# A change to a kernel

A Trainium2 kernel in Tile. Each change is traced through the code before it is run; then its result is given, and at the end why.

## The inputs

From the reference program:

~~~python
D_MODEL = 2048
BATCH = 1
SEQ = 2048
DEPTH = 1
DEC_BATCH = 8
DEC_SEQ = 8
PAST_LEN = 16384
PAGE_SIZE = 128
D_MIX = D_MODEL
LRU_WIDTH = D_MIX // 2
LRU_HEADS = 8
LRU_HEAD_DIM = LRU_WIDTH // LRU_HEADS
LRU_C = 8.0
CONV_WIDTH = 4
SGU_WIDTH = D_MIX - LRU_WIDTH
SGU_HEADS = 8
SGU_HEAD_DIM = SGU_WIDTH // SGU_HEADS
CHUNK = 128
PROJ_WIDTH = 2 * LRU_WIDTH + 3 * SGU_WIDTH
EPS = 1e-6
kernel_name = "hymba_rglru_chunk_sgu_decode_step"
_drawn_inputs = setup_inputs
def setup_inputs(seed: int = 0) -> dict:
    key = jax.random.key(seed)
    ks = jax.random.split(key, 20)
    f32 = jnp.float32
    a_c = jax.random.uniform(ks[9], (DEPTH, LRU_WIDTH), f32, 0.9, 0.999)
    a = a_c ** (1.0 / LRU_C)
    lam = jnp.log(a) - jnp.log1p(-a)
    return {
        "x_prompt": jax.random.normal(ks[0], (BATCH, SEQ, D_MODEL), f32),
        "x_sample": jax.random.normal(ks[1], (DEC_BATCH, DEC_SEQ, D_MODEL), f32),
        "state_rglru_conv": jax.random.normal(ks[2], (DEPTH, DEC_BATCH, CONV_WIDTH - 1, LRU_WIDTH), f32),
        "state_rglru_h": 0.5 * jax.random.normal(ks[3], (DEPTH, DEC_BATCH, LRU_WIDTH), f32),
        "pre_norm_g": 1.0 + 0.02 * jax.random.normal(ks[4], (DEPTH, D_MODEL), f32),
        "post_norm_g": 1.0 + 0.02 * jax.random.normal(ks[5], (DEPTH, D_MODEL), f32),
        "w_in": jax.random.normal(ks[6], (DEPTH, D_MODEL, PROJ_WIDTH), f32) * D_MODEL ** -0.5,
        "conv_w": jax.random.normal(ks[7], (DEPTH, CONV_WIDTH, LRU_WIDTH), f32) * CONV_WIDTH ** -0.5,
        "conv_b": 0.01 * jax.random.normal(ks[8], (DEPTH, LRU_WIDTH), f32),
        "w_rgate": jax.random.normal(ks[10], (DEPTH, LRU_HEADS, LRU_HEAD_DIM, LRU_HEAD_DIM), f32) * LRU_HEAD_DIM ** -0.5,
        "b_rgate": 0.01 * jax.random.normal(ks[11], (DEPTH, LRU_HEADS, LRU_HEAD_DIM), f32),
        "w_igate": jax.random.normal(ks[12], (DEPTH, LRU_HEADS, LRU_HEAD_DIM, LRU_HEAD_DIM), f32) * LRU_HEAD_DIM ** -0.5,
        "b_igate": 0.01 * jax.random.normal(ks[13], (DEPTH, LRU_HEADS, LRU_HEAD_DIM), f32),
        "lru_lambda": lam,
        "sgu_norm_g": 1.0 + 0.02 * jax.random.normal(ks[14], (DEPTH, SGU_WIDTH), f32),
        "w_spatial": jax.random.normal(ks[15], (DEPTH, SGU_HEADS, CHUNK, CHUNK), f32) * CHUNK ** -0.5,
        "b_spatial": 1.0 + 0.02 * jax.random.normal(ks[16], (DEPTH, SGU_HEADS, CHUNK), f32),
        "w_out": jax.random.normal(ks[17], (DEPTH, D_MIX, D_MODEL), f32) * D_MIX ** -0.5,
    }
def setup_inputs(seed=0):
    import zlib
    import numpy as np
    out = dict(_drawn_inputs(seed))
    spreads = {}
    factors = {'post_norm_g': 10.944,
     'b_rgate': 22.653,
     'b_igate': 8.0,
     'sgu_norm_g': 8.181,
     'b_spatial': 14.913}
    for name, (base, spread) in spreads.items():
        noise = np.random.default_rng([zlib.crc32(name.encode()), seed]).standard_normal(out[name].shape)
        drawn = base * np.exp(spread * noise) if base else spread * noise
        out[name] = __import__('jax').numpy.asarray(drawn.astype(out[name].dtype))
    for name, factor in factors.items():
        out[name] = (out[name] * factor).astype(out[name].dtype)
    return out
~~~

## The kernel

This version passes the check below. Parts that the changes do not touch are left out, as marked.

~~~python
from collections import defaultdict
from contextlib import ExitStack
import concourse.bass as bass
import concourse.tile as tile
from concourse import mybir
from concourse.masks import make_identity
from concourse._compat import with_exitstack
F32 = mybir.dt.float32
F32R = mybir.dt.float32r
AF = mybir.ActivationFunctionType
ALU = mybir.AluOpType
AX = mybir.AxisListType
P = 128
D = 2048
KT = D // P
NH = 8
EPS = 1e-6
PROMPT = 2048
NS = 8
LS = 8
SAMP = NS * LS
TP = 512
TH = TP // 2
NG = PROMPT // TP
# ... lines 25 to 27 left out
HALF = KT // 2
Q = 512
W = 1024
DW = 516
CUTS = [slice(0, 256), slice(256, 512), slice(512, 1024)]
HOIST = 50
SPREAD = (2, 5, 8, 11)
LOOK = 3
LOADS = 6
C_PRE, C_POST, C_CW, C_CB, C_BR, C_BI, C_LAM, C_SG = 0, 16, 32, 64, 72, 80, 88, 96
C_N = 104
PROD = ["B11", "P4", "B21", "P2", "P1", "P3", "B22"]
ACTS = ["A11", "A22", "A12", "E", "D1", "D3", "F"]
@with_exitstack
def hybrid_layer(ctx: ExitStack, tc: tile.TileContext, a):
    nc = tc.nc
    PSUM = bass.MemoryType.PSUM
    cp = ctx.enter_context(tc.tile_pool(name="cp", bufs=1))
    wp = ctx.enter_context(tc.tile_pool(name="wp", bufs=3))
    mp = ctx.enter_context(tc.tile_pool(name="mp", bufs=2))
    dp = ctx.enter_context(tc.tile_pool(name="dp", bufs=13))
    hp = ctx.enter_context(tc.tile_pool(name="hp", bufs=1, space=bass.MemoryType.DRAM))
    ps_g = ctx.enter_context(tc.tile_pool(name="ps_g", bufs=6, space=PSUM))
    ps_a = ctx.enter_context(tc.tile_pool(name="ps_a", bufs=2, space=PSUM))
    first = ExitStack()
    zp = first.enter_context(tc.tile_pool(name="zp", bufs=KT))
    gp = first.enter_context(tc.tile_pool(name="gp", bufs=1))
    bp = first.enter_context(tc.tile_pool(name="bp", bufs=14))
    def blk(name, dt=F32):
        return bp.tile([P, T0 + 3], dt, tag="blk", name=name)
    def dbl(name, dt=F32):
        return dp.tile([P, 2, DW], dt, tag="dbl", name=name)
    def flat(t, n):
        return t.rearrange("p a c -> p (a c)")[:, :n]
    def aux(name):
        return ps_a.tile([P, 512], F32, tag="ax", name=name)
    def bank(name):
        return ps_g.tile([P, 512], F32, tag="gm", name=name)
    cv = cp.tile([P, C_N], F32, name="cv")
    nc.sync.dma_start(cv, a["cvec"])
    ident = cp.tile([P, P], F32, name="ident")
    ones = cp.tile([P, P], F32, name="ones")
    def col(base, i):
        return cv[:, base + i:base + i + 1]
    later = tc.keep_in_program_order
    side = nc.gpsimd
    def load_consts():
        wst = cp.tile([P, NH, P], F32, name="wst")
# ... lines 76 to 78 left out
        wss = gp.tile([SAMP, NH, SAMP], F32, name="wss")
# ... lines 80 to 84 left out
        bsb = cp.tile([P, NH, P], F32, name="bsb")
        b = a["b_s"]
        later(nc.gpsimd.dma_start(bsb, bass.AP(tensor=b.tensor, offset=b.offset, ap=[[0, P], [P, NH], [1, P]])))
        st_c = gp.tile([P, NH, NS, 3], F32, name="st_c")
        later(nc.gpsimd.dma_start(st_c, a["st_conv"]))
        st_h = gp.tile([P, NH, NS], F32, name="st_h")
        later(nc.gpsimd.dma_start(st_h, a["st_h"]))
        return wst, wss, bsb, st_c, st_h
    def decay_rate():
        lam = cv[:, C_LAM:C_LAM + NH]
        t = [gp.tile([P, NH], F32, name=f"lm{i}") for i in range(5)]
        later(nc.vector.tensor_scalar(t[0], lam, -1.0, 0.0, op0=ALU.mult, op1=ALU.max))
        later(nc.scalar.activation(t[1], lam, AF.Abs))
        nc.scalar.activation(t[1], t[1], AF.Exp, scale=-1.0)
# ... lines 99 to 107 left out
        pos = cp.tile([P, NH], F32, name="rate_p")
        neg = cp.tile([P, NH], F32, name="rate_n")
# ... lines 110 to 112 left out
    hcar = cp.tile([P, NH], F32, name="hcar")
    ccar = cp.tile([P, NH, 3], F32, name="ccar")
    ncs = gp.tile([P, NH, NS, 3], F32, name="ncs")
    nhs = gp.tile([P, NH, NS], F32, name="nhs")
    state = {}
    def rsqrt_small(ss, n, out, name):
        w = ss.shape[-1]
        s = mp.tile([P, 2, 8], F32, tag="rsm", name=f"rsm{name}")
        m, q = s[:ss.shape[0], 0, :w], s[:ss.shape[0], 1, :w]
        nc.vector.tensor_scalar(m, ss, 1.0 / n, EPS, op0=ALU.mult, op1=ALU.add)
        nc.scalar.activation(q, m, AF.Sqrt)
        nc.vector.reciprocal(out, q)
        nc.vector.tensor_mul(q, out, out)
        nc.vector.tensor_mul(q, q, m)
        nc.vector.tensor_scalar(q, q, -0.5, 1.5, op0=ALU.mult, op1=ALU.add)
        nc.vector.tensor_mul(out, out, q)
    def split(src, hi, lo, scale=None):
        if scale is None:
            nc.scalar.activation(hi, src, AF.Copy)
            nc.vector.tensor_sub(lo, src, hi.bitcast(F32))
        else:
            nc.scalar.activation(hi, src, AF.Copy, scale=scale)
            nc.vector.scalar_tensor_tensor(lo, src, scale, hi.bitcast(F32), op0=ALU.mult, op1=ALU.subtract)
    queue = []
    done = {"load": 0, "hi": 0, "lo": 0}
    def cuts_of(n):
        return CUTS if n < 2 else [slice(0, W)]
    def load_one(n):
        key, src = queue[n]
        src = src()
        raw = wp.tile([P, W], F32, tag="wraw", name="wraw" + "_".join(str(x) for x in key))
        for sl in cuts_of(n):
            nc.sync.dma_start(raw[:, sl], src[:, sl])
        state["raw", key] = raw
    def hi_one(n):
        key = queue[n][0]
        raw = state["raw", key]
        h = wp.tile([P, W], F32R, tag="wh", name="wh" + "_".join(str(x) for x in key))
        for sl in cuts_of(n):
            nc.scalar.activation(h[:, sl], raw[:, sl], AF.Copy)
        state["wh", key] = h
    def lo_one(n):
        key = queue[n][0]
        raw, h = state.pop(("raw", key)), state.pop(("wh", key))
        l = wp.tile([P, W], F32R, tag="wl", name="wl" + "_".join(str(x) for x in key))
        for sl in cuts_of(n):
            nc.vector.tensor_sub(l[:, sl], raw[:, sl], h[:, sl].bitcast(F32))
        state["w", key] = (h, l)
    ONE = {"load": load_one, "hi": hi_one, "lo": lo_one}
    def upto(what, n):
        while done[what] < min(n, len(queue)):
            ONE[what](done[what])
            done[what] += 1
    def prep_to(n):
        while done["lo"] < min(n, len(queue)):
            m = done["lo"] + 1
            for what in ("load", "hi", "lo"):
                upto(what, m)
    def cm_src(w, j, i):
        return a[w][j][:, i * HALF:(i + 1) * HALF, :].rearrange("p a c -> p (a c)")
    def tm_src(w, j, i):
        return a[w][j, i].rearrange("p a c -> p (a c)")
    IN_PAIRS = [(s * NH + h, s * NH + h + 1) for s in (0, 1, 2, 4) for h in range(0, NH, 2)]
    units = [("c", j, 0) for j, _ in IN_PAIRS] + [("w_v", 0, u) for u in range(4)]
    units += [("w_or", q, u) for q in range(2) for u in range(4)]
    def quadrants(unit):
        kind, j, u = unit
        if kind == "c":
            return {"B11": cm_src("w_in", j, 0), "B21": cm_src("w_in", j, 1),
                    "B12": cm_src("w_in", j + 1, 0), "B22": cm_src("w_in", j + 1, 1)}
        return {"B11": tm_src(kind, 2 * j, u), "B21": tm_src(kind, 2 * j, 4 + u),
                "B12": tm_src(kind, 2 * j + 1, u), "B22": tm_src(kind, 2 * j + 1, 4 + u)}
    sums = {}
    def make_sums(unit):
# ... lines 187 to 192 left out
        def put(k, x):
            sums[unit, k] = hp.tile([P, W], F32, name=f"{k}_{nm}")
            side.dma_start(sums[unit, k], x)
# ... lines 196 to 203 left out
    def prod_src(unit, k):
        if k[0] == "P":
            return lambda: sums[unit, k]
        return lambda: quadrants(unit)[k]
    def row_rstd(acc, name):
        st = mp.tile([P, 5], F32, tag="rsS", name=f"rsS{name}")
        rt = mp.tile([P, 5], F32, tag="rsT", name=f"rsT{name}")
        rb = (mp if name[0] == "o" else gp).tile([P, T0], F32, tag=f"rsB{name}", name=f"rsB{name}", bufs=1)
# ... lines 212 to 248 left out
    def ztiles(name, k):
        return [zp.tile([P, T0], F32R, tag=f"z{c}", name=f"{name}{c}_{k}") for c in "hl"]
    def add_squares(key, k, src, name, dve=False):
        if k == 0:
            state[key] = flat(dbl(f"acc{name}"), T0)
            nc.scalar.activation(state[key], src, AF.Square)
        else:
            s = flat(dbl(f"sq{name}_{k}"), T0)
            nc.scalar.activation(s, src, AF.Square)
            eng = nc.vector if dve else nc.gpsimd
            eng.tensor_add(state[key], state[key], s)
    def z_load(k):
        x = flat(dbl(f"xz0_{k}"), T0)
        nc.sync.dma_start(x, a["x0"][k])
        state["x", k] = x
    def z_do(k):
        x = state.pop(("x", k))
        h, l = ztiles("z0", k)
        split(x, h, l, col(C_PRE, k))
        state.setdefault("z", []).append((h, l))
        add_squares("xacc", k, x, "x0", k in SPREAD)
    def norm_a(kind):
        state["nrm", kind] = row_rstd(state.pop(f"{kind}acc"), f"{kind}0")
    def norm_b(kind):
        row_bcast(state.pop(("nrm", kind)), f"{kind}0")
    def cz_do(ks):
        for k in ks:
            h, l = ztiles("c0", k)
            if ("spill", k) in state:
                c = blk(f"cb0_{k}")[:, :T0]
                side.dma_start(c, state.pop(("spill", k)))
            else:
                c = state.pop(("cat", k))[:, :T0]
            split(c, h, l)
            state.setdefault("cz", []).append((h, l))
    def is_v(job):
        return job[0] == "v"
    halves0 = [(0, H0), (H0, H0)]
    def banks(job):
        if ("ps", job) not in state:
            n = NC0 if is_v(job) else 2
            state["ps", job] = [bank(f"gm0{job[0]}{job[1]}_{o}") for o in range(n)]
        return state["ps", job]
    def zsrc(job):
        return state["cz" if job[0] == "out" else "z"]
    def mm_cm(piece, kk):
        job, i = piece
        k = i * HALF + kk
        wh, wl = (w[:, kk * P:(kk + 1) * P] for w in state["w", (0, *job, i)])
        zh, zl = zsrc(job)[k]
        for n_pass, (w, zz) in enumerate(((wh, zh), (wh, zl), (wl, zh))):
            for p, (o, n) in zip(banks(job), halves0):
                nc.tensor.matmul(p[:, :n], w, zz[:, o:o + n],
                                 start=(k == 0 and n_pass == 0), stop=(k == KT - 1 and n_pass == 2))
    def mm_tm(piece, kk, c):
        job, i = piece
        k = 2 * i + kk
        wh, wl = (w[:, kk * Q:(kk + 1) * Q] for w in state["w", (0, *job, i)])
        zh, zl = zsrc(job)[k]
        n = min(P, T0 - c * P)
        p = banks(job)[c]
        for n_pass, (zz, w) in enumerate(((zh, wh), (zh, wl), (zl, wh))):
            nc.tensor.matmul(p[:n], zz[:, c * P:c * P + n], w,
                             start=(k == 0 and n_pass == 0), stop=(k == KT - 1 and n_pass == 2))
    def gemm(step):
        if is_v(step[0][0]):
            for kk in range(2):
                for c in range(NC0):
                    mm_tm(step[0], kk, c)
        else:
            for kk in range(HALF):
                for piece in step:
                    mm_cm(piece, kk)
    def cm_banks(job):
        return [(p[:, :n], o, n) for p, (o, n) in zip(banks(job), halves0)]
    def scaled(job, dst):
        rb = state["rxB"]
        for p, o, n in cm_banks(job):
            nc.vector.tensor_mul(dst[:, o:o + n], p, rb[:, o:o + n])
    def conv(xr, xc, h):
        w = [col(C_CW + 8 * k, h) for k in range(4)]
        nc.scalar.activation(xc[:, :TP], xr[:, :TP], AF.Identity, bias=col(C_CB, h), scale=w[0])
        for k in range(1, 4):
            nc.vector.scalar_tensor_tensor(xc[:, :TP], xr[:, k:k + TP], w[k], xc[:, :TP],
                                           op0=ALU.mult, op1=ALU.add)
        nc.vector.tensor_copy(ccar[:, h, :], xr[:, TP:TP + 3])
    def on_xr(job):
# ... lines 336 to 342 left out
        xs = gp.tile([P, NS, LS + 3], F32, tag="xs", name=f"xsm{h}", bufs=2)
# ... lines 344 to 350 left out
        state["xc", h] = xc
    def gate_weights(g, hp_):
        w2 = flat(dbl(f"wg{g}_{hp_}"), 4 * P)
        side.dma_start(w2.rearrange("p (h c) -> p h c", h=2),
                       a["w_g"][hp_:hp_ + 2].rearrange("h p a c -> p h (a c)"))
        state["gwraw", hp_] = w2
    def gate_weights_split(g, hp_):
        w2h = mp.tile([P, 4 * P], F32R, tag="wgateh", name=f"wgh{g}_{hp_}", bufs=1)
        w2l = mp.tile([P, 4 * P], F32R, tag="wgatel", name=f"wgl{g}_{hp_}", bufs=1)
        split(state.pop(("gwraw", hp_)), w2h, w2l)
        for i in range(2):
            state["gw", hp_ + i] = (w2h[:, 2 * i * P:2 * (i + 1) * P], w2l[:, 2 * i * P:2 * (i + 1) * P])
    def gate_in0(h):
        xc = state["xc", h]
        if h % 2 == 0:
            gate_weights(0, h)
            gate_weights_split(0, h)
        w2h, w2l = state.pop(("gw", h))
        xh, xl = blk(f"xch0_{h}", F32R)[:, :T0], blk(f"xcl0_{h}", F32R)[:, :T0]
        split(xc[:, :T0], xh, xl)
        state["gin", h] = (w2h, w2l, xh, xl)
    def gate_mm0(h):
        w2h, w2l, xh, xl = state.pop(("gin", h))
        for nm, w, b in (("r", 0, C_BR), ("i", 1, C_BI)):
            d = blk(f"{nm}0_{h}")
            ws = slice(w * P, (w + 1) * P)
            for o, n in halves0:
                p = aux(f"g{nm}0_{h}_{o}")
                for n_pass, (ww, xx) in enumerate(((w2h, xh), (w2h, xl), (w2l, xh))):
                    nc.tensor.matmul(p[:, :n], ww[:, ws], xx[:, o:o + n], start=n_pass == 0, stop=n_pass == 2)
                nc.scalar.activation(d[:, o:o + n], p[:, :n], AF.Sigmoid, bias=col(b, h))
            state[nm, h] = d
    def on_silu(job):
        kind, j = job
        h = j - (NH if kind == "gr" else 4 * NH)
        s = blk(f"{kind}0_{h}")
        scaled(job, s)
        nc.scalar.activation(s[:, :T0], s[:, :T0], AF.Silu)
        state[kind, h] = s
    def lru0(hs):
        t = T0
        R, I, A, C, X = {}, {}, {}, {}, {}
# ... lines 393 to 405 left out
        for h in hs:
# ... lines 407 to 411 left out
            tmp = mp.tile([P, NS], F32, tag="ah", name=f"ah{h}")
# ... lines 413 to 423 left out
            sp = hp.tile([P, T0], F32, name=f"cat0_{h}")
            side.dma_start(sp, X[h])
            state["spill", h] = sp
    def on_v0(job):
        _, b = job
        if b == 0:
            state["vss"] = mp.tile([P, 5, 2], F32, tag="vss", name="vss0")
# ... lines 431 to 443 left out
    def norm_v0():
        ss = state["vss"]
        sv = mp.tile([P, 5], F32, tag="vsv", name="vsv0")
        rv = mp.tile([P, 5], F32, tag="vrv", name="vrv0")
# ... lines 448 to 460 left out
    def on_u0(job):
        _, j = job
        h = j - 2 * NH
        u = blk(f"u0_{h}")
        scaled(job, u)
        nc.scalar.activation(u[:, :T0], u[:, :T0], AF.Gelu_apprx_tanh)
        nc.gpsimd.tensor_mul(u[:, :T0], u[:, :T0], state.pop(("gs", h))[:, :T0])
        state["u", h] = u
    def spatial_pe(h, tag):
        p = aux(f"sp{tag}_{h}")
        vs = slice((h % 4) * P, (h % 4 + 1) * P)
        for c in range(TP // P):
            nc.tensor.matmul(p[:, c * P:(c + 1) * P], state["vn", c, h // 4][:, vs], wst[:, h, :],
                             start=True, stop=True)
        return p
    def spatial_dve(h, p, s):
        b = bsb[:, h:h + 1, :].to_broadcast([P, TP // P, P])
        nc.vector.scalar_tensor_tensor(s.rearrange("p (c t) -> p c t", t=P),
                                       p.rearrange("p (c t) -> p c t", t=P), col(C_SG, h), b,
                                       op0=ALU.mult, op1=ALU.add)
    def spatial0(h):
# ... lines 482 to 494 left out
        if h < 6:
            sp = hp.tile([P, T0], F32, name=f"cat0_{NH + h}")
# ... lines 497 to 500 left out
    def on_out0(job):
        _, j = job
        o = blk(f"o0_{j}") if j < 11 else flat(dbl(f"o0_{j}"), T0)
        for p, of, n in cm_banks(job):
            nc.vector.tensor_copy(o[:, of:of + n], p)
        add_squares("oacc", j, o[:, :T0], "o0")
        sp = hp.tile([P, T0], F32, name=f"o0_{j}")
        side.dma_start(sp, o[:, :T0])
        state["o0", j] = sp
    def finish0_load(j):
        o = state["fin", j] = flat(dbl(f"fo0_{j}"), T0)
        side.dma_start(o, state.pop(("o0", j)))
    def finish0_scale(j):
        o = state["fin", j]
        nc.vector.scalar_tensor_tensor(o, o, col(C_POST, j), state["roB"], op0=ALU.mult, op1=ALU.mult)
    def finish0_add(j):
        side.dma_start(state["fin", j], a["x0"][j], accum_op=ALU.add)
    def finish0_store(j):
        side.dma_start(a["y0"][j], state.pop(("fin", j)))
    def stat_load(g, n):
        c, b = divmod(n, 2)
        x = flat(dbl(f"xs{g}_{c}_{b}"), W)
        side.dma_start(x, a[f"xt{g}"][c * P:(c + 1) * P, b * W:(b + 1) * W])
        state["xs", g, n] = x
    def stat_sum(g, n):
        c, b = divmod(n, 2)
        if n == 0:
            state["xss", g] = mp.tile([P, 4, 2], F32, tag="xss", name=f"xss{g}")
        x = state.pop(("xs", g, n))
        nc.scalar.activation(x, x, AF.Square, accum_out=state["xss", g][:, c, b:b + 1])
    def stat_rstd(g):
        sv = mp.tile([P, 4], F32, tag="xsv", name=f"xsv{g}")
        rt = mp.tile([P, 4], F32, tag="xrt", name=f"xrt{g}")
        nc.vector.reduce_sum(sv, state["xss", g], axis=AX.X)
        rsqrt_small(sv, D, rt, f"x{g}")
        state["xd", g] = d = dbl(f"xd{g}")
        id4 = ident.unsqueeze(1).to_broadcast([P, TP // P, P])
        nc.vector.tensor_mul(d[:, 0, :TP].rearrange("p (c t) -> p c t", t=P), id4,
                             rt.unsqueeze(2).to_broadcast([P, TP // P, P]))
    def stat_spread(g):
        state["xp", g] = p = aux(f"nsx{g}")
        nc.tensor.matmul(p, ones, state["xd", g][:, 0, :TP], start=True, stop=True)
    def stat_take(g):
        state["rB", g] = rb = state.pop(("xd", g))[:, 1, :TP]
        nc.vector.tensor_copy(rb, state.pop(("xp", g)))
    def z_raw(g, j):
        x = dbl(f"xr{g}_{j}")
        side.dma_start(x[:, :, :TP], a[f"x{g}"][2 * j:2 * j + 2].rearrange("k p t -> p k t"))
        state["R", g, j] = x
    def z_norm(g, j, rows=(0, 1)):
        x = state["R", g, j]
        for i in rows:
            nc.vector.scalar_tensor_tensor(x[:, i, :TP], x[:, i, :TP], col(C_PRE, 2 * j + i), state["rB", g],
                                           op0=ALU.mult, op1=ALU.mult)
    def parts(key, j):
        lo, hi = state[(*key, j)], state.get((*key, 4 + j))
        q = {"A11": lo[:, :, :TH], "A21": lo[:, :, TH:TP]}
        if hi is not None:
            q["A12"], q["A22"] = hi[:, :, :TH], hi[:, :, TH:TP]
        return q
    PLACE = {"A11": "A11", "A22": "A22", "E": "A22", "A12": "A12", "D3": "A21", "D1": "A11", "F": "A12"}
    def pre(key, c, j):
        q = parts(key, j)
        if c == "D3":
            nc.vector.tensor_sub(q["A21"], q["A11"], q["A21"])
        elif c == "E":
            nc.vector.tensor_add(q["A22"], q["A21"], q["A22"])
        elif c == "D1":
            nc.vector.tensor_sub(q["A11"], q["A11"], q["A22"])
        elif c == "F":
            nc.vector.tensor_sub(q["A12"], q["A12"], q["A22"])
    def z_hi(key, c, j):
        nm = "".join(str(x) for x in key)
        t = (zhi if c in ("A11", "A22") else zlo).tile([P, 2, 2, TH], F32R, tag=f"z{c}", name=f"{nm}{c}_{j}")
        nc.scalar.activation(t[:, 0], parts(key, j)[PLACE[c]], AF.Copy)
        state["Z", c, j] = t
    def z_lo(key, c, j):
        t = state["Z", c, j]
        nc.vector.tensor_sub(t[:, 1], parts(key, j)[PLACE[c]], t[:, 0].bitcast(F32))
    def mm_quad(unit_pair, r, p, bk):
        h, l = state["w", unit_pair]
        out = bk[:, p * TH:(p + 1) * TH]
        cont = PROD[r] in ("B21", "B22")
        for kk in range(HALF):
            t = state["Z", ACTS[r], kk // 2]
            zh, zl = t[:, 0, kk % 2], t[:, 1, kk % 2]
            wh, wl = h[:, kk * P:(kk + 1) * P], l[:, kk * P:(kk + 1) * P]
            for n_pass, (w, zz) in enumerate(((wh, zh), (wh, zl), (wl, zh))):
                nc.tensor.matmul(out, w, zz, start=(not cont and p == 0 and kk == 0 and n_pass == 0),
                                 stop=(kk == HALF - 1 and n_pass == 2), skip_group_check=True)
    def mm_wide(key, r, u, bks):
        h, l = state["w", key]
        cont = PROD[r] in ("B21", "B22")
        for kl in range(2):
            kk = 2 * u + kl
            t = state["Z", ACTS[r], kk // 2]
            wh, wl = h[:, kl * Q:(kl + 1) * Q], l[:, kl * Q:(kl + 1) * Q]
            for b in range(2):
                zh, zl = (t[:, i, kk % 2, b * P:(b + 1) * P] for i in range(2))
                for n_pass, (zz, w) in enumerate(((zh, wh), (zh, wl), (zl, wh))):
                    nc.tensor.matmul(bks[b], zz, w, start=(not cont and kk == 0 and n_pass == 0),
                                     stop=(kk == HALF - 1 and n_pass == 2), skip_group_check=True)
    BANK = {"B11": "a", "P4": "e", "P2": "b", "B21": "a", "P3": "c", "P1": "d", "B22": "d"}
# ... lines 604 to 621 left out
    def at2(s, f, *args):
        tasks[s].append((f, *args))
    def quad(g, name, unit_pairs, put):
        bks, tmp = {}, {}
        def mm(r, p, key):
            b = BANK[PROD[r]]
            if p == 0 and b not in bks:
                bks[b] = bank(f"q{g}{name}{b}")
            mm_quad(key, r, p, bks[b])
        def take_product(r):
            if r == 0:
                t = dbl(f"uw{g}{name}")
                tmp.update(U=t[:, 0, :TP], D=t[:, 1, :TP])
            evac(r, bks, tmp, put)
        for r, k in enumerate(PROD):
            for p, u in enumerate(unit_pairs):
                key = (g, *u, k)
                steps2.append((mm, r, p, key))
            early[len(steps2)].append((take_product, r))
    def wide(g, name, kind, q, put):
        bks, tmp = {}, {}
        def mm(r, u, key):
            b = BANK[PROD[r]]
            if u == 0 and b not in bks:
                bks[b] = [bank(f"w{g}{name}{b}{i}") for i in range(2)]
            mm_wide(key, r, u, bks[b])
        def take_product(r, i):
            if i == 0 and r == 0:
                tmp["U"] = dbl(f"U{g}{name}")
            elif i == 0 and PROD[r] == "P1":
                tmp["D"] = dbl(f"D{g}{name}")
            evac(r, {x: y[i] for x, y in bks.items()}, {x: y[:, i, :TP] for x, y in tmp.items()},
                 lambda n, half, *args: put(n, half, i, tmp, *args))
        for r, k in enumerate(PROD):
            for u in range(4):
                steps2.append((mm, r, u, (g, kind, q, u, k)))
            for i in range(2):
                early[len(steps2) + (i if k != "P1" else 0)].append((take_product, r, i))
    def take(dst, ps, other, op, func=None):
        if op is None:
            nc.scalar.activation(dst, ps, func or AF.Copy)
            return
        nc.vector.tensor_tensor(dst, ps, other, op=op)
        if func is not None:
            nc.scalar.activation(dst, dst, func)
    def two(x):
        return x if isinstance(x, list) or x is None else [x[:, :TH], x[:, TH:]]
    def take_two(dst, ps, other, op):
        for i in range(2):
            take(dst[i], two(ps)[i], None if other is None else two(other)[i], op)
        return dst
    def put_xg(g, hp_):
        def put(n, half, ps, other, op, last=True):
            if n == 0 and half == 0:
                xr = state["xr", g, hp_] = dbl(f"xr{g}_{hp_}")
                state["gr", g, hp_] = dbl(f"gr{g}_{hp_}")
                nc.vector.tensor_copy(xr[:, :, :3], ccar[:, hp_:hp_ + 2, :])
            xr, gr = state["xr", g, hp_], state["gr", g, hp_]
            sl = slice(half * TH, (half + 1) * TH)
            return take_two([xr[:, n, 3 + half * TH:3 + (half + 1) * TH], gr[:, n, sl]], ps, other, op)
        return put
    def conv_first(g, hp_, i):
        if i == 0:
            state["xc", g, hp_] = dbl(f"xc{g}_{hp_}")
        xr, xc = state["xr", g, hp_][:, i], state["xc", g, hp_][:, i]
        nc.scalar.activation(xc[:, :TP], xr[:, :TP], AF.Identity, bias=col(C_CB, hp_ + i), scale=col(C_CW, hp_ + i))
    def conv_tap(g, hp_, i, k):
        xr, xc = state["xr", g, hp_][:, i], state["xc", g, hp_][:, i]
        nc.vector.scalar_tensor_tensor(xc[:, :TP], xr[:, k:k + TP], col(C_CW + 8 * k, hp_ + i), xc[:, :TP],
                                       op0=ALU.mult, op1=ALU.add)
        if i == 1 and k == 3:
            nc.vector.tensor_copy(ccar[:, hp_:hp_ + 2, :], state.pop(("xr", g, hp_))[:, :, TP:TP + 3])
    def act(key, func):
        t = state[key][:, :, :TP]
        nc.scalar.activation(t, t, func)
    def gate_hi(g, hp_):
        xh = dbl(f"xch{g}_{hp_}", F32R)
        nc.scalar.activation(xh[:, :, :TP], state["xc", g, hp_][:, :, :TP], AF.Copy)
        state["xh", g, hp_] = xh
    def gate_lo(g, hp_):
        xl = dbl(f"xcl{g}_{hp_}", F32R)
        nc.vector.tensor_sub(xl[:, :, :TP], state["xc", g, hp_][:, :, :TP],
                             state["xh", g, hp_][:, :, :TP].bitcast(F32))
        state["xl", g, hp_] = xl
    def gate_mm(g, hp_, w):
        xh, xl = state["xh", g, hp_], state["xl", g, hp_]
        ws = slice(w * P, (w + 1) * P)
        for i in range(2):
            w2h, w2l = state["gw", hp_ + i]
            state["gp", i] = p = aux(f"g{w}_{g}_{hp_ + i}")
            for n_pass, (ww, xx) in enumerate(((w2h, xh), (w2h, xl), (w2l, xh))):
                nc.tensor.matmul(p, ww[:, ws], xx[:, i, :TP], start=n_pass == 0, stop=n_pass == 2)
    def gate_sig(g, hp_, w):
        nm, b = (("r", C_BR), ("i", C_BI))[w]
        t = state[nm, g, hp_] = dbl(f"{nm}{g}_{hp_}")
        for i in range(2):
            nc.scalar.activation(t[:, i, :TP], state.pop(("gp", i)), AF.Sigmoid, bias=col(b, hp_ + i))
    def lru_tanh(g, hp_):
        R, t = state["r", g, hp_], dbl(f"t{g}_{hp_}")
        state["t", g, hp_] = t
        for i in range(2):
            nc.scalar.activation(t[:, i, :TP], R[:, i, :TP], AF.Tanh, scale=pos[:, hp_ + i:hp_ + i + 1])
    def lru_exp(g, hp_):
        R = state["r", g, hp_]
        for i in range(2):
            nc.scalar.activation(R[:, i, :TP], R[:, i, :TP], AF.Exp, scale=neg[:, hp_ + i:hp_ + i + 1])
    def lru_sq(g, hp_):
        q = state["q", g, hp_] = dbl(f"q{g}_{hp_}")
        nc.scalar.activation(q[:, :, :TP], state["r", g, hp_][:, :, :TP], AF.Square)
    def lru_mult(g, hp_):
        t = state["t", g, hp_][:, :, :TP]
        nc.vector.scalar_tensor_tensor(t, state.pop(("q", g, hp_))[:, :, :TP], 1.0, t, op0=ALU.add, op1=ALU.mult)
    def mul(dst, src):
        d = state[dst][:, :, :TP]
        nc.vector.tensor_mul(d, d, state[src][:, :, :TP])
    def lru_scan(g, hp_, i):
        h = hp_ + i
        X = state["xc", g, hp_]
        nc.vector.tensor_tensor_scan(X[:, i, :TP], state["r", g, hp_][:, i, :TP], state["i", g, hp_][:, i, :TP],
                                     hcar[:, h:h + 1], op0=ALU.mult, op1=ALU.add)
        nc.vector.tensor_copy(hcar[:, h:h + 1], X[:, i, TP - 1:TP])
    def lru_end(g, hp_):
        mul(("xc", g, hp_), ("gr", g, hp_))
        state["C", g, hp_ // 2] = state["xc", g, hp_]
    def put_v(g):
        fresh = {}
        def put(n, half, i, tmp, ps, other, op, last=True):
            if ("vss", g) not in state:
                state["vss", g] = mp.tile([P, 4, 2], F32, tag="vss", name=f"vss{g}")
            if n == 0:
                if (half, 0) not in fresh:
                    fresh[half, 0] = dbl(f"vn{g}_{half}")
                t = fresh[half, 0]
            else:
                t = tmp["U" if half == 0 else "D"]
            c = 2 * half + i
            v = t[:, i, :Q]
            take(v, ps, other, op, AF.Gelu_apprx_tanh if last else None)
            if not last:
                return v
            state["vn", c, n] = v
            s = mp.tile([P, Q], F32, tag="junk", name=f"vq{g}_{c}_{n}", bufs=1)
            nc.scalar.activation(s, v, AF.Square, accum_out=state["vss", g][:, c, n:n + 1])
        return put
    def norm_v(g):
        sv = mp.tile([P, 4], F32, tag="vsv", name=f"vsv{g}")
        rv = state["rv", g] = mp.tile([P, 4], F32, tag="vrv", name=f"vrv{g}")
        nc.vector.reduce_sum(sv, state["vss", g], axis=AX.X)
        rsqrt_small(sv, NH * P, rv, f"v{g}")
    def scale_v(g, b):
        for c in range(4):
            v = state["vn", c, b]
            nc.vector.tensor_scalar(v, v, state["rv", g][:, c:c + 1], None, op0=ALU.mult)
    def put_ug(g, hp_):
        def put(n, half, ps, other, op, last=True):
            if n == 0 and half == 0:
                state["u", g, hp_], state["gs", g, hp_] = dbl(f"u{g}_{hp_}"), dbl(f"gs{g}_{hp_}")
            u, gs = state["u", g, hp_], state["gs", g, hp_]
            sl = slice(half * TH, (half + 1) * TH)
            return take_two([u[:, n, sl], gs[:, n, sl]], ps, other, op)
        return put
    def spatial_prod(g, hp_, i):
        state["sp"] = spatial_pe(hp_ + i, str(g))
    def spatial_take(g, hp_, i):
        if i == 0:
            state["s", g, hp_] = dbl(f"s{g}_{hp_}")
        spatial_dve(hp_ + i, state["sp"], state["s", g, hp_][:, i, :TP])
    def end_u(g, hp_):
        mul(("u", g, hp_), ("gs", g, hp_))
        state["C", g, 4 + hp_ // 2] = state["u", g, hp_]
    def put_o(g, q):
        fresh = {}
        def put(n, half, i, tmp, ps, other, op, last=True):
            if ("oss", g) not in state:
                state["oss", g] = mp.tile([P, 4, 4], F32, tag="oss", name=f"oss{g}")
# ... lines 797 to 807 left out
            s = mp.tile([P, Q], F32, tag="junk", name=f"oq{g}_{c}_{qq}", bufs=1)
            nc.scalar.activation(s, o, AF.Square, accum_out=state["oss", g][:, c, qq:qq + 1])
            if g == NG - 1:
                state["o", g, c, qq] = o
            elif q == 1:
                state["fin", g, half, qq] = t
            elif i == 1:
                sp = hp.tile([P, 2, Q], F32, name=f"o{g}_{qq}_{half}")
                side.dma_start(sp, t[:, :, :Q])
                state["osp", g, half, qq] = sp
        return put
    def out_rstd(g):
        sv = mp.tile([P, 4], F32, tag="osv", name=f"osv{g}")
        state["ors", g] = mp.tile([P, 4], F32, tag="ors", name=f"ors{g}")
        nc.vector.reduce_sum(sv, state["oss", g], axis=AX.X)
        rsqrt_small(sv, D, state["ors", g], f"o{g}")
    def load_gq(g, q):
        gq = state["gq", q] = dbl(f"gq{g}_{q}")
        pg = a["post_g"]
        nc.sync.dma_start(gq[:, :, :Q], bass.AP(tensor=pg.tensor, offset=pg.offset + 2 * q * Q,
                                                ap=[[0, P], [Q, 2], [1, Q]]))
    def gq(qq):
        return state["gq", qq // 2][:, qq % 2, :Q]
    def rows(name, g, half, qq):
        return a[f"{name}{g}"][half * TH:(half + 1) * TH, qq * Q:(qq + 1) * Q].rearrange("(b p) c -> p b c", p=P)
    def finish_load(g, half, qq):
        o = state["fin", g, half, qq] = dbl(f"fo{g}_{half}_{qq}")
        side.dma_start(o[:, :, :Q], state.pop(("osp", g, half, qq)))
    def finish_scale(g, half, qq):
        o = state["fin", g, half, qq]
        for i in range(2):
            c = 2 * half + i
            nc.vector.scalar_tensor_tensor(o[:, i, :Q], o[:, i, :Q], state["ors", g][:, c:c + 1], gq(qq),
                                           op0=ALU.mult, op1=ALU.mult)
    def finish_add(g, half, qq):
        side.dma_start(state["fin", g, half, qq][:, :, :Q], rows("xt", g, half, qq), accum_op=ALU.add)
    def finish_store(g, half, qq):
        side.dma_start(rows("y", g, half, qq), state.pop(("fin", g, half, qq))[:, :, :Q])
    def last_finish(g, c, qq):
        o = state["o", g, c, qq]
        x = dbl(f"lx{g}_{c}_{qq}")[:, 0, :Q]
        nc.sync.dma_start(x, a[f"xt{g}"][c * P:(c + 1) * P, qq * Q:(qq + 1) * Q])
        nc.vector.scalar_tensor_tensor(o, o, state["ors", g][:, c:c + 1], gq(qq), op0=ALU.mult, op1=ALU.mult)
        nc.vector.tensor_add(x, x, o)
        nc.sync.dma_start(a[f"y{g}"][c * P:(c + 1) * P, qq * Q:(qq + 1) * Q], x)
    jobs = []
    for hp_ in range(0, NH, 2):
        jobs += [("xr", hp_), ("xr", hp_ + 1), ("gr", NH + hp_), ("gr", NH + hp_ + 1)]
    jobs += [("v", 0), ("v", 1)]
    for h in range(0, NH, 2):
        jobs += [("gs", 4 * NH + h), ("gs", 4 * NH + h + 1), ("u", 2 * NH + h), ("u", 2 * NH + h + 1)]
    jobs += [("out", j) for j in range(KT)]
    steps = []
    for job in jobs:
        kind, j = job
        pcs = [(job, i) for i in range(KT // 2 if is_v(job) else 2)]
        if job == ("xr", 0):
            other = ("xr", 1)
            steps += [[pcs[0], (other, 0)], [pcs[1]], [(other, 1)]]
        elif job == ("xr", 1):
            continue
        else:
            steps += [[p] for p in pcs]
    for s in steps:
        for job, i in s:
            kind, j = job
            if is_v(job):
                src = lambda j=j, i=i: tm_src("w_v", j, i)
            else:
                src = lambda w="w_out" if kind == "out" else "w_in", j=j, i=i: cm_src(w, j, i)
            queue.append(((0, *job, i), src))
    XG = [[("c", h, 0), ("c", NH + h, 0)] for h in range(0, NH, 2)]
    UG = [[("c", 2 * NH + h, 0), ("c", 4 * NH + h, 0)] for h in range(0, NH, 2)]
    for g in range(1, NG):
        def add_quad(us):
            for k in PROD:
                for u in us:
                    queue.append(((g, *u, k), prod_src(u, k)))
        def add_wide(kind, q):
            for k in PROD:
                for u in range(4):
                    queue.append(((g, kind, q, u, k), prod_src((kind, q, u), k)))
        for us in XG:
            add_quad(us)
        add_wide("w_v", 0)
        for us in UG:
            add_quad(us)
        for q in range(2):
            add_wide("w_or", q)
    pos_of = {key: n for n, (key, _) in enumerate(queue)}
    handlers = {"xr": on_xr, "gr": on_silu, "gs": on_silu, "v": on_v0, "u": on_u0, "out": on_out0}
    mid = {}
    plan = {job: [(handlers[job[0]], job)] for job in jobs}
    def at(job, f, *args):
        plan[job].append((f, *args))
    f0, f1, f2 = jobs[:3]
    plan[f0], plan[f1] = [], []
    plan[f2] = [(norm_a, "x")]
    mid[jobs[3]] = [(norm_b, "x")] + [(handlers[f[0]], f) for f in (f0, f1, f2)] + [(gate_in0, 0), (gate_in0, 1)]
    for hp_ in range(0, NH, 2):
        i = jobs.index(("gr", NH + hp_ + 1))
        if hp_ == 0:
            i += 1
        else:
            at(jobs[i - 1], gate_in0, hp_)
            at(jobs[i - 1], gate_in0, hp_ + 1)
        plan[jobs[i]] = [(gate_mm0, hp_), (gate_mm0, hp_ + 1)] + plan[jobs[i]]
        at(jobs[i + 1], lru0, (hp_, hp_ + 1))
    at(("v", 1), norm_v0)
    for h in range(NH - 2):
        at(("gs", 4 * NH + h + 2), spatial0, h)
    end = ("u", 3 * NH - 1)
    plan[end] = ([(cz_do, range(8))] + plan[end]
                 + [(spatial0, NH - 2), (cz_do, range(8, 14)), (spatial0, NH - 1), (cz_do, range(14, 16))])
    by_step = defaultdict(list)
    clock, when = 0.0, []
    for s in steps:
        when.append(clock)
        clock += sum(6.8 if is_v(job) else 6.3 for job, _ in s)
    for n, u in enumerate(units):
        t = 60 + 20.5 * n
        by_step[next(i for i, x in enumerate(when) if x >= t)].append((make_sums, u))
    for n in range(8):
        at(("out", 8 + n // 4), stat_load, 1, n)
        at(("out", 9 + n // 4), stat_sum, 1, n)
    for f in (stat_rstd, stat_spread, stat_take):
        at(("out", 11), f, 1)
    for j in range(8):
        at(("out", 10 + j // 2), z_raw, 1, j)
        at(("out", 12 + j // 3), z_norm, 1, j)
    z_load(0)
    make_identity(nc, ident)
    nc.vector.memset(ones, 1.0)
    warm = cp.tile([P, 1], F32, name="warm")
    nc.scalar.activation(warm, ones[:, :1], AF.Copy)
    prep_to(1)
    for k in range(KT):
        for n in (1, 2) if k == 0 else range(k + 2, min(k + 3, KT)):
            z_load(n)
        z_do(k)
        for n, kk in ((2, 0), (3, 5), (4, 9)):
            if k == kk:
                prep_to(n)
    pos, neg = decay_rate()
    wst, wss, bsb, st_c, st_h = load_consts()
    for n, step in enumerate(steps):
        for f, *args in by_step[n]:
            f(*args)
        job, i = step[0]
        prep_to(pos_of[(0, *job, i)] + LOOK)
        gemm(step)
        for job, i in step:
            if i == 0:
                for f, *args in mid.get(job, []):
                    f(*args)
            if i == (KT // 2 - 1 if is_v(job) else 1):
                for f, *args in plan[job]:
                    f(*args)
    nc.gpsimd.dma_start(a["o_cs"], ncs)
    nc.gpsimd.dma_start(a["o_hs"], nhs)
    first.close()
    zlo = ctx.enter_context(tc.tile_pool(name="zlo", bufs=4, reuse_waits="tile"))
    zhi = ctx.enter_context(tc.tile_pool(name="zhi", bufs=4, reuse_waits="tile"))
    for c in ACTS:
        for j in range(4):
            if c == "E":
                pre(("R", 1), "D3", j)
            if c in ("E", "D1", "F"):
                pre(("R", 1), c, j)
            z_hi(("R", 1), c, j)
            z_lo(("R", 1), c, j)
    def combine(key, c, j, s):
        at2(s, z_hi, key, c, j)
        at2(s + 1, z_lo, key, c, j)
    for g in range(1, NG):
        G = len(steps2)
        V, U, O, R2 = G + 56, G + 84, G + 140, G + 168
        for n, us in enumerate(XG):
            quad(g, f"xg{n}", us, put_xg(g, 2 * n))
            e, k = len(steps2), (g, 2 * n)
            at2(e - 8, gate_weights, *k)
            at2(e - 3, gate_weights_split, *k)
            at2(e, conv_first, *k, 0)
            at2(e + 1, conv_first, *k, 1)
            for m in range(6):
                at2(e + 1 + m // 2, conv_tap, *k, m // 3, 1 + m % 3)
            at2(e + 4, gate_hi, *k)
            at2(e + 5, gate_lo, *k)
            at2(e + 6, act, ("gr", *k), AF.Silu)
            late[e + 6].append((gate_mm, *k, 0))
            at2(e + 7, gate_sig, *k, 0)
            late[e + 8].append((gate_mm, *k, 1))
            at2(e + 9, gate_sig, *k, 1)
            at2(e + 10, lru_tanh, *k)
            ts = (11, 11, 12, 13, 14, 18, 20, 21, 22) if n < 3 else (10, 11, 11, 12, 13, 14, 15, 16, 17)
            for t, (f, *args) in zip(ts, ((mul, ("i", *k), ("xc", *k)), (lru_exp, *k), (lru_sq, *k), (lru_mult, *k),
                                          (act, ("t", *k), AF.Sqrt), (mul, ("i", *k), ("t", *k)),
                                          (lru_scan, *k, 0), (lru_scan, *k, 1), (lru_end, *k))):
                at2(e + t, f, *args)
        wide(g, "v", "w_v", 0, put_v(g))
        if g == 1:
            for j in range(KT):
                t = 4 + 3 * j // 2 if j < 10 else V + 11 + 2 * (j - 10)
                at2(t, finish0_load, j)
                t = max(t + 3, 9)
                at2(t, finish0_scale, j)
                at2(t + 1, finish0_add, j)
                at2(t + 4, finish0_store, j)
        else:
            at2(G - 1, load_gq, g - 1, 1)
            for n in range(4):
                k = (g - 1, (1, 1, 0, 0)[n], (3, 2, 2, 3)[n])
                at2(G + 4 + n, finish_scale, *k)
                at2(G + 5 + n, finish_add, *k)
                at2(G + 10 + n, finish_store, *k)
            at2(G + 8, load_gq, g - 1, 0)
            for n in range(4):
                k = (g - 1, n % 2, n // 2)
                at2(G + 5 + n, finish_load, *k)
                at2(G + 11 + n, finish_scale, *k)
                at2(G + 12 + n, finish_add, *k)
                at2(G + 17 + n, finish_store, *k)
        at2(U + 2, norm_v, g)
        at2(U + 3, scale_v, g, 0)
        at2(U + 5, scale_v, g, 1)
        for n, us in enumerate(UG):
            quad(g, f"ug{n}", us, put_ug(g, 2 * n))
            e, k = len(steps2), (g, 2 * n)
            for i in range(2):
                late[e - 10 + 2 * i].append((spatial_prod, *k, i))
                at2(e - 9 + 2 * i, spatial_take, *k, i)
            at2(e + 1, act, ("u", *k), AF.Gelu_apprx_tanh)
            at2(e + 2, mul, ("u", *k), ("s", *k))
            at2(e + 3, act, ("gs", *k), AF.Silu)
            at2(e + 4, end_u, *k)
        B, key = O - 14, ("C", g)
        for j in range(4):
            combine(key, "A11", j, B + 3 + j)
            combine(key, "A22", j, (B + 7, B + 7, B + 8, O + 5)[j])
            at2((B + 8, B + 10, B + 12, O + 2)[j], pre, key, "D3", j)
            combine(key, "A12", j, (B + 9, B + 11, B + 12, O + 6)[j])
            s = (B + 10, B + 13, O + 1, O + 7)[j]
            at2(s, pre, key, "E", j)
            combine(key, "E", j, s + 1)
            at2(O + 8 + j, pre, key, "D1", j)
            combine(key, "D1", j, O + 9 + j)
            combine(key, "D3", j, O + 13 + j)
            at2(O + 17 + j, pre, key, "F", j)
            combine(key, "F", j, O + 18 + j)
        for q in range(2):
            wide(g, f"o{q}", "w_or", q, put_o(g, q))
        at2(len(steps2) + 2, out_rstd, g)
        if g + 1 < NG:
            for n in range(8):
                at2(O + 2 + 3 * n // 2, stat_load, g + 1, n)
                at2(O + 5 + 3 * n // 2, stat_sum, g + 1, n)
            at2(O + 18, stat_rstd, g + 1)
            late[O + 19].append((stat_spread, g + 1))
            at2(O + 20, stat_take, g + 1)
            for j in range(8):
                at2(O + 18 + j, z_raw, g + 1, j)
                for i in range(2):
                    at2(O + 22 + 2 * j + i, z_norm, g + 1, j, (i,))
            key = ("R", g + 1)
            for j in range(4):
                combine(key, "A11", j, R2 + 2 + j)
                combine(key, "A22", j, R2 + 8 + j)
                at2(R2 + 10 + j, pre, key, "D3", j)
                combine(key, "A12", j, R2 + 12 + j)
                at2(R2 + 14 + j, pre, key, "E", j)
                combine(key, "E", j, R2 + 16 + j)
                at2(R2 + 18 + j, pre, key, "D1", j)
                combine(key, "D1", j, R2 + 19 + j)
                combine(key, "D3", j, R2 + 23 + j)
                at2(R2 + 21 + j, pre, key, "F", j)
                combine(key, "F", j, R2 + 26 + j)
    for q in range(2):
        at2(len(steps2) - 3 + 2 * q, load_gq, NG - 1, q)
    late[4].append((norm_a, "o"))
    late[7].append((norm_b, "o"))
    base = pos_of[steps2[0][3]]
    with tc.manual_schedule():
        for s in range(len(steps2) + 4):
            upto("load", base + s + LOADS)
            upto("hi", base + s + LOOK)
            for f, *args in early[s] + tasks[s]:
                f(*args)
            upto("lo", base + s + LOOK)
            if s < len(steps2):
                f, *args = steps2[s]
                f(*args)
            for f, *args in late[s]:
                f(*args)
    g = NG - 1
    for qq in (0, 1, 2, 3):
        for c in range(4):
            last_finish(g, c, qq)
    nc.gpsimd.dma_start(a["o_cp"], ccar)
    nc.gpsimd.dma_start(a["o_hp"], hcar)
def _layout(inp):
    import numpy as np
    f = {k: np.asarray(v) for k, v in inp.items()}
    xs = f["x_sample"].reshape(SAMP, D)
    xpr = f["x_prompt"][0]
    ins = {}
    for g in range(NG):
        xg = xpr[g * TP:(g + 1) * TP]
        if g == 0:
            xg = np.concatenate([xg, xs], axis=0)
        else:
            ins[f"xt{g}"] = np.ascontiguousarray(xg)
        ins[f"x{g}"] = np.ascontiguousarray(xg.T.reshape(KT, P, xg.shape[0]))
    def wblk(w):
        n = w.shape[1] // P
        return np.ascontiguousarray(w.reshape(KT, P, n, P).transpose(2, 1, 0, 3))
    ins["w_in"] = wblk(f["w_in"][0])
    ins["w_out"] = wblk(f["w_out"][0])
    def wrow(w):
        n = w.shape[1] // Q
        return np.ascontiguousarray(w.reshape(KT // 2, 2, P, n, Q).transpose(3, 0, 2, 1, 4))
    ins["w_v"] = wrow(f["w_in"][0][:, 3 * NH * P:4 * NH * P])
    ins["w_or"] = wrow(f["w_out"][0])
    chan = lambda v: v.reshape(-1, P).T
    ins["cvec"] = np.ascontiguousarray(np.concatenate(
        [chan(f["pre_norm_g"][0]), chan(f["post_norm_g"][0])]
        + [chan(f["conv_w"][0][k]) for k in range(4)]
        + [chan(f["conv_b"][0]), chan(f["b_rgate"][0].reshape(-1)), chan(f["b_igate"][0].reshape(-1)),
           chan(f["lru_lambda"][0]), chan(f["sgu_norm_g"][0])], axis=1))
    ins["w_g"] = np.ascontiguousarray(np.stack([f["w_rgate"][0], f["w_igate"][0]], axis=2))
    ins["w_sT"] = np.ascontiguousarray(f["w_spatial"][0].transpose(2, 0, 1))
    ins["w_ss"] = np.ascontiguousarray(np.tile(ins["w_sT"][:LS, :, :LS], (NS, 1, NS)))
    ins["b_s"] = np.ascontiguousarray(f["b_spatial"][0])
    ins["post_g"] = np.ascontiguousarray(f["post_norm_g"][0])
    ins["sgu_g"] = np.ascontiguousarray(f["sgu_norm_g"][0])
    ins["st_conv"] = np.ascontiguousarray(f["state_rglru_conv"][0].reshape(NS, 3, NH, P).transpose(3, 2, 0, 1))
    ins["st_h"] = np.ascontiguousarray(f["state_rglru_h"][0].reshape(NS, NH, P).transpose(2, 1, 0))
    return ins
def kernel(**inputs):
    import numpy as np
    import concourse.bacc as bacc
    from concourse.bass_utils import run_bass_kernel_spmd
    ins = _layout(inputs)
    nc = bacc.Bacc("TRN2", target_bir_lowering=False, num_devices=1, dynamic_dma_scratch_size=2048)
    a = {}
    for k, v in ins.items():
        a[k] = nc.dram_tensor(k, v.shape, mybir.dt.from_np(v.dtype), kind="ExternalInput").ap()
    outs = {f"y{g}": (TP, D) if g else (KT, P, T0) for g in range(NG)}
    outs.update(o_cp=(P, NH, 3), o_hp=(P, NH), o_cs=(P, NH, NS, 3), o_hs=(P, NH, NS), o_v=(SAMP, NH * P))
    for k, s in outs.items():
        a[k] = nc.dram_tensor(k, s, F32, kind="ExternalOutput").ap()
# ... lines 1158 to 1170 left out
~~~

## The check

Each version is built for the chip and then run in the instruction-level simulator with its race detector on. The run must end, and the outputs must be finite and agree with the reference within bounds. A version can fail by a data race, a semaphore race, a deadlock, NaN or inf, wrong values, a read of memory that it has not written, or a refusal by the build. The simulator fills memory that was never written with NaN and refuses most reads of bytes that still belong to an earlier tile. Tile gives a tile its slot at its first write; tiles of one tag take their slots in the order in which the code first writes them, while other ready work may be reordered; a deadlock over slots is found when the kernel is built.

## Change 1, to the kernel above

~~~diff
--- before.py
+++ after.py
@@ -928,13 +928,14 @@
         t = 60 + 20.5 * n
         by_step[next(i for i, x in enumerate(when) if x >= t)].append((make_sums, u))
     for n in range(8):
-        at(("out", 8 + n // 4), stat_load, 1, n)
-        at(("out", 9 + n // 4), stat_sum, 1, n)
-    for f in (stat_rstd, stat_spread, stat_take):
-        at(("out", 11), f, 1)
+        at(("out", 3 + n // 2), stat_load, 1, n)
+        at(("out", 5 + n // 2), stat_sum, 1, n)
+    at(("out", 9), stat_rstd, 1)
+    at(("out", 10), stat_spread, 1)
+    at(("out", 10), stat_take, 1)
     for j in range(8):
-        at(("out", 10 + j // 2), z_raw, 1, j)
-        at(("out", 12 + j // 3), z_norm, 1, j)
+        at(("out", 8 + j // 2), z_raw, 1, j)
+        at(("out", 11 + j // 3), z_norm, 1, j)
     z_load(0)
     make_identity(nc, ident)
     nc.vector.memset(ones, 1.0)
@@ -968,24 +969,30 @@
     first.close()
     zlo = ctx.enter_context(tc.tile_pool(name="zlo", bufs=4, reuse_waits="tile"))
     zhi = ctx.enter_context(tc.tile_pool(name="zhi", bufs=4, reuse_waits="tile"))
-    for c in ACTS:
+    for c in ("A11", "A22"):
         for j in range(4):
-            if c == "E":
-                pre(("R", 1), "D3", j)
-            if c in ("E", "D1", "F"):
-                pre(("R", 1), c, j)
             z_hi(("R", 1), c, j)
             z_lo(("R", 1), c, j)
+    for c in ("D3", "E", "D1"):
+        for j in range(4):
+            pre(("R", 1), c, j)
     def combine(key, c, j, s):
         at2(s, z_hi, key, c, j)
         at2(s + 1, z_lo, key, c, j)
+    for j in range(4):
+        combine(("R", 1), "A12", j, j // 2)
+        combine(("R", 1), "E", j, 2 + j // 2)
+        combine(("R", 1), "D1", j, 4 + j // 2)
+        combine(("R", 1), "D3", j, 6 + j // 2)
+        at2(5 + j, pre, ("R", 1), "F", j)
+        combine(("R", 1), "F", j, 8 + j // 2)
     for g in range(1, NG):
         G = len(steps2)
         V, U, O, R2 = G + 56, G + 84, G + 140, G + 168
         for n, us in enumerate(XG):
             quad(g, f"xg{n}", us, put_xg(g, 2 * n))
             e, k = len(steps2), (g, 2 * n)
-            at2(e - 8, gate_weights, *k)
+            at2(e - 8 if g > 1 or n else e - 5, gate_weights, *k)
             at2(e - 3, gate_weights_split, *k)
             at2(e, conv_first, *k, 0)
             at2(e + 1, conv_first, *k, 1)
@@ -1007,9 +1014,9 @@
         wide(g, "v", "w_v", 0, put_v(g))
         if g == 1:
             for j in range(KT):
-                t = 4 + 3 * j // 2 if j < 10 else V + 11 + 2 * (j - 10)
+                t = 12 + 2 * j if j < 8 else V + 3 + 2 * (j - 8)
                 at2(t, finish0_load, j)
-                t = max(t + 3, 9)
+                t += 3
                 at2(t, finish0_scale, j)
                 at2(t + 1, finish0_add, j)
                 at2(t + 4, finish0_store, j)
@@ -1017,16 +1024,18 @@
             at2(G - 1, load_gq, g - 1, 1)
             for n in range(4):
                 k = (g - 1, (1, 1, 0, 0)[n], (3, 2, 2, 3)[n])
-                at2(G + 4 + n, finish_scale, *k)
-                at2(G + 5 + n, finish_add, *k)
-                at2(G + 10 + n, finish_store, *k)
-            at2(G + 8, load_gq, g - 1, 0)
+                t = G + (5, 7, 9, 11)[n]
+                at2(t, finish_scale, *k)
+                at2(t + 1, finish_add, *k)
+                at2(t + 6, finish_store, *k)
+            at2(V + 2, load_gq, g - 1, 0)
             for n in range(4):
                 k = (g - 1, n % 2, n // 2)
-                at2(G + 5 + n, finish_load, *k)
-                at2(G + 11 + n, finish_scale, *k)
-                at2(G + 12 + n, finish_add, *k)
-                at2(G + 17 + n, finish_store, *k)
+                t = V + 9 + 4 * n
+                at2(t - 6, finish_load, *k)
+                at2(t, finish_scale, *k)
+                at2(t + 1, finish_add, *k)
+                at2(t + 6, finish_store, *k)
         at2(U + 2, norm_v, g)
         at2(U + 3, scale_v, g, 0)
         at2(U + 5, scale_v, g, 1)
~~~

### Trace

1. Hunks in order.
 - Hunk 1, `plan`: `stat_load` moves to out 3..6, `stat_sum` to out 5..8, `stat_rstd` to 9, `stat_spread`/`stat_take` to 10, `z_raw` to 8..11, `z_norm` to 11..13. Touches tag `dbl` (13 slots), tag `ax`, and `xss`.
 - Hunk 2: only A11 and A22 are split before the manual schedule. `pre` D3, E and D1 run there too; A12, E, D1, D3 and F are split in `tasks`, F's `pre` at steps 5..8. Touches the `zlo` tags and the eight `xr1_*` tiles.
 - Hunk 3: `gate_weights` of the first quad moves from step 6 to step 9.
 - Hunk 4: `finish0_*` gets new steps (loads at 12+2j, then V+3+2(j-8)).
 - Hunk 5: `finish_*` of g>1 gets new steps; `load_gq(g-1, 0)` moves to V+2.

2. Hunk 1, name order. `stat_load` n runs at out 3,3,4,4,5,5,6,6 and `stat_sum` n two outs later, so `state.pop(("xs", g, n))` finds its tile. The last sum is at out 8 and `stat_rstd` at out 9. At out 10 spread is appended before take, so `state["xp", 1]` exists. `z_norm` 0 at out 11 reads `state["rB", 1]` from out 10 and `xr1_0` from out 8. `z_norm` 7 at out 13 follows `z_raw` 7 at out 11. All names are bound before they are read.

3. Hunk 1, slots. Can `dbl` fill up before the manual schedule? Held across the outs are `acco0`, `xd1` from out 9, and `xr1_0..7`: ten in all. Each out after out 0 also needs an `sqo0_*` tile and, from j=11, an `o0_*` tile. That is twelve at once, and those two leave after an add and a DMA that need no later slot. During out 3..8 up to about six `xs` tiles stand beside `acco0` and a square, since R starts only at out 8. No tile waits for one behind it.

4. Hunk 2, values. The old order per j was D3, E, D1, with F last.
 - New D3: `q["A21"]` = A11 - A21 for all j. Then E: A22 = A21 + A22. Then D1: A11 = A11 - A22.
 - A11 and A22 must be split before being overwritten: `z_hi` and `z_lo` for both stand earlier in the code, and Tile orders a write after reads of the same tile.
 - F overwrites A12. `z_lo` of A12 for j=3 is at step 1+1=2 and `pre` F j=3 at step 8. F subtracts the A22 that already holds E, as before. Values agree.

5. Hunk 2, steps. Does each matmul follow its split? `PROD` gives each product two steps in the first quad: A12 at 4-5, E at 6-7, D1 at 8-9, D3 at 10-11, F at 12-13. The last `z_lo` steps are A12 at 2, E at 4, D1 at 6, D3 at 8, F at 10. `pre` F j=2 at 7 and j=3 at 8 precede `z_hi` F at 9. Tasks precede the matmul within a step. Each tag has four tiles and `bufs=4`, all first used here, so no wait on an older Z tile arises. Closed.

6. Hunks 2 and 3, slots in steps 0..14. `xr1_0..3` now live to D3's `z_lo` (steps 7, 8) and `xr1_4..7` to F's (steps 9, 10). Beside these eight: `acco0` until `late[4]` (body of `row_rstd` left out), `uw` from step 2, and `xr` and `gr` of quad 0 from about step 6, since bank "a" is complete after B21 (`evac` is left out). Step 6 gives 8+3=11. `gate_weights` at step 9 takes one more, by when `xr1_0..3` are gone. It is split at step 11, so the DMA is still ahead of its reader. Closed.

7. Hunk 4, first part. Tile j lives from load 12+2j to store 19+2j, about four at once. Quad 0 has e=14, quad 1 has e=28.
 - Step 20: `gr`, `xc`, `xh`, `xl` of quad 0, `uw`, `xr`, `gr`, `wg` of quad 1, and fo1..fo4 make 12.
 - Step 22: `r` is added, with fo2..fo5: 13.
 - Step 26: `gr`, `xc`, `r`, `i`, `t`, `q`, `uw`, `xr`, `gr` and fo4..fo7: 13.
 - Step 30: nine and fo6, fo7: 11.
 The limit is met exactly and not passed. A load may wait for a store issued earlier on the same queue, which needs nothing later.

8. Hunk 4, second part, V=56. At step 63 `lru_scan` of quad 2 is appended ahead of `gate_sig` of quad 3, so `r` and `i` leave before `r` of quad 3 and fo10 come: 13. At step 67 the list is four `xc`, `gr`, `U`, `r`, `i`, `t`, `q` (10) with fo9, fo10, fo11 and the load of fo12: 14. One more than the slots, so the wait must be followed.

9. Who can free a slot for fo12? `q` is last read by `lru_mult` at step 68 on VectorE. Nothing printed before it on VectorE needs a gpsimd instruction behind fo12's load: fo11's scale comes after it. In `early[68]` the first `vn` tile also needs a slot. C11 is already whole in its bank, so its `take` would be a ScalarE activation (`evac` left out), and ScalarE stalls there, not VectorE. `lru_mult` still runs since `q` was written at step 67. fo12 then loads, gpsimd reaches fo9's store (68), and `vn` gets that slot. fo13 (69) waits for `t`, read last at step 70 by VectorE after a ScalarE Sqrt that is free by then. No circle closes with in-order engines; a builder that allocates strictly in code order could object.

10. Hunk 5. First part: the scales of kept `fin` tiles run at G+5..G+11, all before `load_gq(g-1, 0)` at V+2, and use `gq` 1 from G-1; qq 2 and 3 belong to it, qq 0 and 1 to the second. Names agree: loads at V+3..V+15, scales six steps later. At V+11: the same ten, `gq`, and three `fin` tiles make 14. `lru_mult` at V+12 frees `q` for the load. `vn` on ScalarE then waits for the store of the first `fin` at V+15. Ahead of that store on gpsimd is the add at V+14, which needs the scale at V+13 on VectorE. That scale precedes VectorE's `lo` of V+13, the first printed item there to need stalled ScalarE work. So the store is reached and the slot comes free.

11. DMA accumulates: `finish_add` follows the scale on the same tile and the store follows the add; Tile supplies the completion waits, which the Trainium skill's DMA page requires for a read of landed data. Input `x0` and `xt` rows are only read.

12. Weighing. Data order, names and Z splits hold. The only strain is `dbl` at V+11, one or two tiles over 13 in code order. It resolves by VectorE's `lru_mult` and stores already queued, so a deadlock at the build remains possible but not shown. The forecast is a pass; the riskiest access is fo12's first write, closed by `lru_mult` releasing `q`.

Verdict before the run: it passes the check (chance of passing: 60 in 100).

### Result

The version passed the check. It also gave the right result on a Trainium2 chip.

## Why change 1 passed

A near version deadlocked:

~~~text
DeadlockException: Deadlock detected!
Tile gr1_0_8181 (needed by I-8184, InstActivation from kernel.py::662) is waiting for a slot of tag 'dbl' of pool 'dp' (bufs=13); all of that tag's slots are held by dgo0_8119, fo0_0_8088, fo0_1_8148, uw1xg0_8007, xr1_0_7003, xr1_0_8180, xr1_1_7005, xr1_2_7138, xr1_3_7140, xr1_4_7263, xr1_5_7265, xr1_6_7391, xr1_7_7393.
Tile wraw1_c_0_0_B22_8221 (needed by I-8222, InstDMACopy from kernel.py::145) is waiting for a slot of tag 'wraw' of pool 'wp' (bufs=3); all of that tag's slots are held by wraw1_c_0_0_P3_8137, wraw1_c_8_0_P1_8078, wraw1_c_8_0_P3_8176.
[cut]
~~~

From that version to this one:

~~~diff
--- before.py
+++ after.py
@@ -993,5 +993,5 @@
             quad(g, f"xg{n}", us, put_xg(g, 2 * n))
             e, k = len(steps2), (g, 2 * n)
-            at2(e - 8, gate_weights, *k)
+            at2(e - 8 if g > 1 or n else e - 5, gate_weights, *k)
             at2(e - 3, gate_weights_split, *k)
             at2(e, conv_first, *k, 0)
@@ -1015,7 +1015,7 @@
         if g == 1:
             for j in range(KT):
-                t = 4 + 3 * j // 2 if j < 10 else V + 11 + 2 * (j - 10)
+                t = 12 + 2 * j if j < 8 else V + 3 + 2 * (j - 8)
                 at2(t, finish0_load, j)
-                t = max(t + 3, 9)
+                t += 3
                 at2(t, finish0_scale, j)
                 at2(t + 1, finish0_add, j)
~~~

The rule comes from the code and the message: tag `dbl` has `bufs=13`, and under `tc.manual_schedule()` a first write that finds no slot stalls its engine, ahead of the work on it that could free one. The tightest early place is step 6, where `take_product` of B21 first writes `xr1_0` and `gr1_0` of the first quad. At that step all eight raw `xr1_*` tiles still live, because D3's `z_hi`/`z_lo` run at steps 6 to 8 and F's at 8 to 10.

In the near version `t = 4 + 3 * j // 2` loaded `fo0_0` at step 4 and `fo0_1` at step 5. The message's holders are eight raw tiles, `dgo0`, `uw1xg0`, the new `xr1_0_8180` and those two: 13. `gr1_0`, needed by activation I-8184, was the fourteenth. ScalarE stalls there, ahead of D3's splits. The `fo` tiles cannot leave either: scale is at step 9, store at 13.

Now `t = 12 + 2 * j if j < 8` puts the first load at step 12, so `gr1_0` makes 12. `e - 5` moves `gate_weights` from step 6 to 9; `wg` is not among the holders, but at step 6 it would have been the thirteenth, so the move keeps a slot spare there. Either edit alone: not run.

The trace in hindsight. The pass was forecast; step 6 examined the deciding place but miscounted it. "Step 6 gives 8+3=11" is false: the message lists `dgo0` still held, so eight raw tiles, `dgo0`, `uw1xg0`, `xr1_0` and `gr1_0` make 12. It also never credits the moved `finish0_load`. Step 12, "The only strain is `dbl` at V+11", does not weigh step 6, which stands at 12, or steps 22 and 26, at 13; none of these is over the limit. Step 3's "up to about six `xs` tiles" is four in code order, since sums 0 and 1 precede loads 4 and 5 at out 5. Steps 8 to 10 recount to 14 at V+11 and rested on the left-out `evac`; the pass settles their deadlock doubt.

To carry over. When work is moved into a manually scheduled section, count every tile of a shared tag at each first write, including those made by helper routines, and where the count passes the slots check that some work able to free a slot neither sits behind the stalled instruction on its engine nor waits for work that does.
